# Causal mask of the prompt attention moved from a Vector add to a TensorE accumulation step

A Trainium2 kernel in raw Bass, reviewed for correctness before it was run.

## The reference

~~~python
import jax, jax.numpy as jnp
from jax import lax
import numpy as np
D_MODEL = 1024
BATCH = 1
SEQ = 1024
DEPTH = 1
DEC_BATCH = 8
DEC_SEQ = 1
PAST_LEN = 2048
PAGE_SIZE = 128
MIX_WIDTH = D_MODEL
MLA_WIDTH = D_MODEL // 2
GLA_WIDTH = MIX_WIDTH - MLA_WIDTH
MLA_HEADS = 4
MLA_V = MLA_WIDTH // MLA_HEADS
MLA_NOPE = 128
MLA_ROPE = 64
Q_RANK = (3 * D_MODEL) // 8
KV_RANK = D_MODEL // 4
MLA_SCALE = (MLA_NOPE + MLA_ROPE) ** -0.5
ROPE_THETA = 10000.0
Q_BLOCK = 128
GLA_HEADS = 4
GLA_DV = GLA_WIDTH // GLA_HEADS
GLA_DK = GLA_DV // 2
GATE_RANK = 16
GATE_TAU = 16.0
GLA_CHUNK = 64
D_FF = 4 * D_MODEL
ALPHA = (2.0 * DEPTH) ** 0.25
BETA = (8.0 * DEPTH) ** -0.25
EPS = 1e-5
IN_SIZES = (Q_RANK, KV_RANK, MLA_ROPE, GLA_HEADS * GLA_DK, GLA_HEADS * GLA_DK,
            GLA_WIDTH, GATE_RANK, GLA_WIDTH)
IN_COLS = sum(IN_SIZES)
kernel_name = 'hymba_mla_gla_deepnorm_decode_step'
def rms_norm(x, g):
    xf = x.astype(jnp.float32)
    return (xf * lax.rsqrt(jnp.mean(xf * xf, -1, keepdims=True) + EPS) * g).astype(x.dtype)
def layer_norm(x, g, b):
    xf = x.astype(jnp.float32)
    mu = jnp.mean(xf, -1, keepdims=True)
    var = jnp.mean(jnp.square(xf - mu), -1, keepdims=True)
    return ((xf - mu) * lax.rsqrt(var + EPS) * g + b).astype(x.dtype)
def rope_tables(pos):
    inv = ROPE_THETA ** (-jnp.arange(0, MLA_ROPE, 2, dtype=jnp.float32) / MLA_ROPE)
    ang = pos.astype(jnp.float32)[:, None] * inv[None, :]
    return jnp.cos(ang), jnp.sin(ang)
def apply_rope(x, cos, sin):
    half = MLA_ROPE // 2
    x1, x2 = x[..., :half], x[..., half:]
    return jnp.concatenate([x1 * cos - x2 * sin, x2 * cos + x1 * sin], -1).astype(x.dtype)
def mixer_inputs(x, pos, w_in, q_norm, w_uq, kv_norm, w_uk, w_gate2, b_gate):
    B, T, _ = x.shape
    idx = np.cumsum(IN_SIZES)[:-1].tolist()
    cq, ckv, kr, gq, gk, gv, gr, gg = jnp.split(x @ w_in, idx, axis=-1)
    cos, sin = rope_tables(pos)
    q = (rms_norm(cq, q_norm) @ w_uq).reshape(B, T, MLA_HEADS, MLA_NOPE + MLA_ROPE)
    q_nope, q_rope = q[..., :MLA_NOPE], q[..., MLA_NOPE:]
    q_rope = apply_rope(q_rope, cos[:, None, :], sin[:, None, :])
    k_rope = apply_rope(kr, cos, sin)
    ckv = rms_norm(ckv, kv_norm)
    q_lat = jnp.einsum('bthn,rhn->bthr', q_nope, w_uk)
    gla_q = gq.reshape(B, T, GLA_HEADS, GLA_DK) * (GLA_DK ** -0.5)
    gla_k = gk.reshape(B, T, GLA_HEADS, GLA_DK)
    gla_v = gv.reshape(B, T, GLA_HEADS, GLA_DV)
    loga = jax.nn.log_sigmoid((gr @ w_gate2 + b_gate).astype(jnp.float32)) / GATE_TAU
    loga = loga.reshape(B, T, GLA_HEADS, GLA_DK)
    return q_lat, q_rope, ckv, k_rope, gla_q, gla_k, gla_v, loga, gg
def mla_prompt(q_lat, q_rope, ckv, krope):
    B, T = ckv.shape[:2]
    key_pos = jnp.arange(T)
    def block(i):
        start = i * Q_BLOCK
        qs = lax.dynamic_slice_in_dim(q_lat, start, Q_BLOCK, axis=1)
        qr = lax.dynamic_slice_in_dim(q_rope, start, Q_BLOCK, axis=1)
        s = (jnp.einsum('bqhr,bkr->bhqk', qs, ckv)
             + jnp.einsum('bqhe,bke->bhqk', qr, krope)).astype(jnp.float32) * MLA_SCALE
        qpos = start + jnp.arange(Q_BLOCK)
        s = jnp.where(key_pos[None, :] <= qpos[:, None], s, -jnp.inf)
        p = jax.nn.softmax(s, axis=-1).astype(ckv.dtype)
        return jnp.einsum('bhqk,bkr->bqhr', p, ckv)
    o = lax.map(block, jnp.arange(T // Q_BLOCK))
    return jnp.moveaxis(o, 0, 1).reshape(B, T, MLA_HEADS, KV_RANK)
def mla_sample(q_lat, q_rope, c_past, kr_past, c_new, kr_new):
    T = c_new.shape[1]
    s_past = jnp.einsum('bthr,bsr->bhts', q_lat, c_past) + jnp.einsum('bthe,bse->bhts', q_rope, kr_past)
    s_new = jnp.einsum('bthr,bur->bhtu', q_lat, c_new) + jnp.einsum('bthe,bue->bhtu', q_rope, kr_new)
    tri = jnp.arange(T)[:, None] >= jnp.arange(T)[None, :]
    s_new = jnp.where(tri, s_new.astype(jnp.float32), -jnp.inf)
    s = jnp.concatenate([s_past.astype(jnp.float32), s_new], -1) * MLA_SCALE
    p = jax.nn.softmax(s, axis=-1).astype(c_new.dtype)
    P = c_past.shape[1]
    return (jnp.einsum('bhts,bsr->bthr', p[..., :P], c_past)
            + jnp.einsum('bhtu,bur->bthr', p[..., P:], c_new))
def gla_prompt(q, k, v, loga):
    B, T = q.shape[:2]
    N = T // GLA_CHUNK
    def chunks(a):
        return a.reshape(B, N, GLA_CHUNK, a.shape[2], a.shape[3]).transpose(0, 3, 1, 2, 4).astype(jnp.float32)
    qf, kf, vf, g = chunks(q), chunks(k), chunks(v), chunks(loga)
    b = jnp.cumsum(g, axis=3)
    b_last = b[..., -1:, :]
    q_t = qf * jnp.exp(b)
    k_t = kf * jnp.exp(-b)
    k_h = kf * jnp.exp(b_last - b)
    tri = jnp.arange(GLA_CHUNK)[:, None] >= jnp.arange(GLA_CHUNK)[None, :]
    A = jnp.where(tri, jnp.einsum('bhnid,bhnjd->bhnij', q_t, k_t), 0.0)
    o_intra = jnp.einsum('bhnij,bhnjv->bhniv', A, vf)
    kv_chunk = jnp.einsum('bhnjd,bhnjv->bhndv', k_h, vf)
    decay = jnp.exp(b_last[..., 0, :])
    def step(S, inp):
        dec, kv = inp
        return dec[..., None] * S + kv, S
    S0 = jnp.zeros((B, GLA_HEADS, GLA_DK, GLA_DV), jnp.float32)
    S_fin, S_prev = lax.scan(step, S0, (jnp.moveaxis(decay, 2, 0), jnp.moveaxis(kv_chunk, 2, 0)))
    S_prev = jnp.moveaxis(S_prev, 0, 2)
    o = o_intra + jnp.einsum('bhnid,bhndv->bhniv', q_t, S_prev)
    o = o.transpose(0, 2, 3, 1, 4).reshape(B, T, GLA_HEADS, GLA_DV)
    return o, S_fin
def gla_recurrent(S0, q, k, v, loga):
    xs = tuple(jnp.moveaxis(a.astype(jnp.float32), 1, 0) for a in (q, k, v, loga))
    def step(S, inp):
        qt, kt, vt, gt = inp
        S = jnp.exp(gt)[..., None] * S + kt[..., :, None] * vt[..., None, :]
        return S, jnp.einsum('bhd,bhdv->bhv', qt, S)
    S_fin, o = lax.scan(step, S0.astype(jnp.float32), xs)
    return jnp.moveaxis(o, 0, 1), S_fin
def mixer_output(o_lat, gla_o, gg, w_uv, gla_norm, w_out, dtype):
    B, T = gg.shape[:2]
    mla = jnp.einsum('bthr,rhv->bthv', o_lat, w_uv).reshape(B, T, MLA_WIDTH)
    gla = rms_norm(gla_o.astype(dtype), gla_norm) * jax.nn.silu(gg.reshape(B, T, GLA_HEADS, GLA_DV))
    return jnp.concatenate([mla, gla.reshape(B, T, GLA_WIDTH)], -1) @ w_out
def post_block(x, mix, ln1_g, ln1_b, w1, w2, ln2_g, ln2_b):
    x = layer_norm(ALPHA * x + mix, ln1_g, ln1_b)
    h = jnp.square(jax.nn.relu(x @ w1)) @ w2
    return layer_norm(ALPHA * x + h, ln2_g, ln2_b)
def setup_inputs(seed: int = 0) -> dict:
    key = jax.random.key(seed)
    ks = jax.random.split(key, 24)
    n_pages = PAST_LEN // PAGE_SIZE
    n_used = DEC_BATCH * n_pages
    n_phys = n_used + n_used // 4
    nrm = jax.random.normal
    f32 = jnp.float32
    L = DEPTH
    page_table = jax.random.permutation(ks[5], n_phys)[:n_used].reshape(DEC_BATCH, n_pages).astype(jnp.int32)
    return {
        'x_prompt': nrm(ks[0], (BATCH, SEQ, D_MODEL), f32),
        'x_sample': nrm(ks[1], (DEC_BATCH, DEC_SEQ, D_MODEL), f32),
        'cache_ckv': nrm(ks[2], (L, n_phys, PAGE_SIZE, KV_RANK), f32),
        'cache_krope': nrm(ks[3], (L, n_phys, PAGE_SIZE, MLA_ROPE), f32),
        'state_gla': 0.5 * nrm(ks[4], (L, DEC_BATCH, GLA_HEADS, GLA_DK, GLA_DV), f32),
        'page_table': page_table,
        'w_in': nrm(ks[6], (L, D_MODEL, IN_COLS), f32) * D_MODEL ** -0.5,
        'mla_q_norm': 1.0 + 0.02 * nrm(ks[7], (L, Q_RANK), f32),
        'mla_w_uq': nrm(ks[8], (L, Q_RANK, MLA_HEADS * (MLA_NOPE + MLA_ROPE)), f32) * Q_RANK ** -0.5,
        'mla_kv_norm': 1.0 + 0.02 * nrm(ks[9], (L, KV_RANK), f32),
        'mla_w_uk': nrm(ks[10], (L, KV_RANK, MLA_HEADS, MLA_NOPE), f32) * KV_RANK ** -0.5,
        'mla_w_uv': nrm(ks[11], (L, KV_RANK, MLA_HEADS, MLA_V), f32) * (BETA * KV_RANK ** -0.5),
        'gla_w_gate2': nrm(ks[12], (L, GATE_RANK, GLA_HEADS * GLA_DK), f32) * GATE_RANK ** -0.5,
        'gla_b_gate': 0.1 * nrm(ks[13], (L, GLA_HEADS * GLA_DK), f32),
        'gla_norm': 1.0 + 0.02 * nrm(ks[14], (L, GLA_DV), f32),
        'w_out': nrm(ks[15], (L, MIX_WIDTH, D_MODEL), f32) * (BETA * MIX_WIDTH ** -0.5),
        'ln1_g': 1.0 + 0.02 * nrm(ks[16], (L, D_MODEL), f32),
        'ln1_b': 0.02 * nrm(ks[17], (L, D_MODEL), f32),
        'mlp_w1': nrm(ks[18], (L, D_MODEL, D_FF), f32) * (BETA * D_MODEL ** -0.5),
        'mlp_w2': nrm(ks[19], (L, D_FF, D_MODEL), f32) * (BETA * D_FF ** -0.5),
        'ln2_g': 1.0 + 0.02 * nrm(ks[20], (L, D_MODEL), f32),
        'ln2_b': 0.02 * nrm(ks[21], (L, D_MODEL), f32),
    }
def reference(x_prompt, x_sample, cache_ckv, cache_krope, state_gla, page_table,
              w_in, mla_q_norm, mla_w_uq, mla_kv_norm, mla_w_uk, mla_w_uv,
              gla_w_gate2, gla_b_gate, gla_norm, w_out, ln1_g, ln1_b,
              mlp_w1, mlp_w2, ln2_g, ln2_b):
    DB, T_new = x_sample.shape[:2]
    pos_p = jnp.arange(x_prompt.shape[1], dtype=jnp.int32)
    pos_s = PAST_LEN + jnp.arange(T_new, dtype=jnp.int32)
    xp, xs = x_prompt, x_sample
    ckv_p_l, kr_p_l, S_p_l, ckv_s_l, kr_s_l, S_s_l = [], [], [], [], [], []
    for l in range(DEPTH):
        proj = (w_in[l], mla_q_norm[l], mla_w_uq[l], mla_kv_norm[l], mla_w_uk[l],
                gla_w_gate2[l], gla_b_gate[l])
        q_lat, q_rope, ckv, krope, gq, gk, gv, ga, gg = mixer_inputs(xp, pos_p, *proj)
        o_lat = mla_prompt(q_lat, q_rope, ckv, krope)
        gla_o, S_p = gla_prompt(gq, gk, gv, ga)
        mix = mixer_output(o_lat, gla_o, gg, mla_w_uv[l], gla_norm[l], w_out[l], xp.dtype)
        xp = post_block(xp, mix, ln1_g[l], ln1_b[l], mlp_w1[l], mlp_w2[l], ln2_g[l], ln2_b[l])
        ckv_p_l.append(ckv)
        kr_p_l.append(krope)
        S_p_l.append(S_p.astype(state_gla.dtype))
        q_lat, q_rope, ckv, krope, gq, gk, gv, ga, gg = mixer_inputs(xs, pos_s, *proj)
        c_past = cache_ckv[l][page_table].reshape(DB, -1, KV_RANK)
        kr_past = cache_krope[l][page_table].reshape(DB, -1, MLA_ROPE)
        o_lat = mla_sample(q_lat, q_rope, c_past, kr_past, ckv, krope)
        gla_o, S_s = gla_recurrent(state_gla[l], gq, gk, gv, ga)
        mix = mixer_output(o_lat, gla_o, gg, mla_w_uv[l], gla_norm[l], w_out[l], xs.dtype)
        xs = post_block(xs, mix, ln1_g[l], ln1_b[l], mlp_w1[l], mlp_w2[l], ln2_g[l], ln2_b[l])
        ckv_s_l.append(ckv)
        kr_s_l.append(krope)
        S_s_l.append(S_s.astype(state_gla.dtype))
    return (xp, xs, jnp.stack(ckv_p_l), jnp.stack(kr_p_l), jnp.stack(S_p_l),
            jnp.stack(ckv_s_l), jnp.stack(kr_s_l), jnp.stack(S_s_l))
_drawn_inputs = setup_inputs
def setup_inputs(seed=0):
    import zlib
    import numpy as np
    out = dict(_drawn_inputs(seed))
    spreads = {}
    factors = {'cache_ckv': 7.721,
     'cache_krope': 8.0,
     'mla_q_norm': 8.0,
     'mla_w_uk': 2.968,
     'gla_norm': 25.905,
     'ln1_g': 7.692,
     'ln1_b': 7.842,
     'ln2_g': 8.718,
     'ln2_b': 8.11}
    for name, (base, spread) in spreads.items():
        noise = np.random.default_rng([zlib.crc32(name.encode()), seed]).standard_normal(out[name].shape)
        drawn = base * np.exp(spread * noise) if base else spread * noise
        out[name] = __import__('jax').numpy.asarray(drawn.astype(out[name].dtype))
    for name, factor in factors.items():
        out[name] = (out[name] * factor).astype(out[name].dtype)
    return out
~~~

## The kernel before

This version passed the check below.

Parts that the change does not touch are left out, as marked.

~~~python
from contextlib import ExitStack
import concourse.bass as bass
from concourse import mybir
ALU = mybir.AluOpType
ACT = mybir.ActivationFunctionType
AX = mybir.AxisListType
F32 = mybir.dt.float32
F32R = mybir.dt.float32r
U32 = mybir.dt.uint32
I32 = mybir.dt.int32
P = 128
D = 1024
TP, NB = 1024, 8
T = TP + NB
BLK = T // 3
KD = D // P
TT = TP // P + 1
QR, KVR, ROPE, NOPE = 384, 256, 64, 128
HEADS, DK, DV, GR = 4, 64, 128, 16
CH = 64
NCH = TP // CH
PAST, PAGE = 2048, 128
PAGES = PAST // PAGE
N_PHYS = NB * PAGES + NB * PAGES // 4
DFF = 4096
ALPHA = 2.0 ** 0.25
EPS = 1e-5
SCALE = (NOPE + ROPE) ** -0.5
NEG = -1.0e30
OFF = dict(cq=0, ckv=384, kr=640, gq=704, gk=960, gv=1216, gr=1728, gg=1744)
TILES = [("cq", OFF["cq"] + P * i) for i in range(3)] + [("ckv", OFF["ckv"] + P * i) for i in range(2)]
# ... lines 32 to 34 left out
NT = len(TILES)
ROW_CQ, ROW_CKV, ROW_KR, ROW_GQ, ROW_GK, ROW_GV, ROW_GG = 0, 3, 5, 6, 8, 10, 14
def tile_rows(m):
    return ROPE + GR if m == ROW_KR else P
PG = 8
NU = NB * PAGES // PG
PW = 2 * PAGE + PAGE // 2 + KVR
CONST_COLS = {}
# ... lines 43 to 47 left out
CONST_W = _at
def tok(t):
    return (t * P, P) if t < TP // P else (TP, NB)
def hymba_step(nc, a, out, scratch, zs, hvs, w2s):
    with ExitStack() as ctx:
        def sem(name):
            return ctx.enter_context(nc.semaphore(name))
        def sb(at, name, shape, dt=F32):
            assert at % 8 == 0, name
            with nc.sbuf_tensor(name + "_below", [P, at], F32):
                with nc.sbuf_tensor(name, shape, dt) as t:
                    return t
        psum = ctx.enter_context(nc.psum_tensor("psum", [P, 8, 512], F32))
# ... lines 61 to 63 left out
        PERSIST = 8 + CONST_W + 40 + NB * PAGES
        mixT = sb(PERSIST, "mixT", [P, KD, T])
        AREA = PERSIST + KD * T
        def const(name, rows=P):
            c, w = CONST_COLS[name]
            return consts[0:rows, c:c + w]
# ... lines 70 to 101 left out
        def plink(pool, ins):
            steps["pool"] += 1
            ins.then_inc(pool_step, 1)
            pool.wait_ge(pool_step, steps["pool"])
        def dlink(dve, ins):
            steps["dve"] += 1
            ins.then_inc(dve_step, 1)
# ... lines 109 to 122 left out
        STAGE_AT = at - 2 * T
# ... lines 124 to 152 left out
        GLA_IN = AREA + 28352
        assert at <= GLA_IN
        PAGE_RING = 2 * PG * PW
        KW = PW - KVR
        kpages = sb(GLA_IN, "k_pages", [P, 2, PG, KW])
        vpages = sb(GLA_IN + 2 * PG * KW, "v_pages", [P, 2, PG, KVR])
        WUQ_AT = GLA_IN + PAGE_RING + T + 256
# ... lines 160 to 167 left out
        X_PARTS = [(b, h) for b in range(3) for h in range(2)]
# ... lines 169 to 180 left out
        SCORE_AT = {13 + 7 * u // 4: u for u in range(NU)}
        VALUE_AT = {p + 1: u for p, u in SCORE_AT.items()}
        GATE_AT, GATE_LN_AT = {23: 0, 25: 1, 27: 2, 30: 3, 32: 4}, 34
        X_MEAN_AT = {8: 0, 9: 1, 10: 2}
# ... lines 185 to 212 left out
        def sp_project(sp):
            def load_w(m):
# ... lines 215 to 217 left out
                M = tile_rows(m)
# ... lines 219 to 269 left out
        def pe_project(pe):
            for m in range(NT):
                M = tile_rows(m)
# ... lines 273 to 289 left out
        def act_project(act):
            for i in range(6):
                if i == 0:
                    split_hi(act, 0)
                act.wait_ge(x_loaded[i], 16)
                act.activation(x_part(xTh, i), x_part(xraw, i), ACT.Copy).then_inc(xh_done, 1)
                if i == 3:
                    split_hi(act, 1)
            for m in range(ROW_GG):
# ... lines 299 to 301 left out
                M = tile_rows(m)
                act.wait_ge(proj_mm, m + 1)
                if m <= ROW_KR:
                    dst = dcq[:, m, :] if m < ROW_CKV else dck[:, m - ROW_CKV, :] if m < ROW_KR else dkr[0:ROPE, :]
                    act.activation(dst, psum[0:min(M, ROPE) if m == ROW_KR else P, 3 * (m % 2) + 2, BLK - NB:BLK], ACT.Copy).then_inc(dc_done, 1)
                if m >= 2:
                    act.wait_ge(proj_stored[m % 2], 16 * (m // 2))
                act.activation(pstage[0:M, m % 2, :].rearrange("p (b c) -> p b c", b=3),
                               psum[0:M, 3 * (m % 2):3 * (m % 2) + 3, 0:BLK], ACT.Copy).then_inc(proj_out, 1)
                act_decode(act, 3 * m + 2)
            for s in range(SLOTS):
                act_slot(act, s)
        def split_hi(act, m):
            M = tile_rows(m)
            act.wait_ge(win_loaded[m % 2], 16 * (m // 2 + 1))
            if m >= 2:
                act.wait_ge(proj_mm, m - 1)
            act.activation(winh[:, m % 2, :, 0:M], w1raw[:, m % 2, :, 0:M], ACT.Copy).then_inc(winh_done, 1)
        def split_lo(dve, m):
            M = tile_rows(m)
# ... lines 322 to 521 left out
        def dve_decode(dve, p):
# ... lines 523 to 579 left out
            if p in SCORE_AT:
# ... lines 581 to 584 left out
                dlink(dve, dve.tensor_reduce(mcol[:, c:c + 1], ds.of(key)[:, 0:PG * 32], AX.X, ALU.max))
                dve.tensor_scalar(dbias[:, c:c + 1], mcol[:, c:c + 1], -SCALE, const("rowmask")[:, 0:1], ALU.mult, ALU.add).then_inc(bias_done, 1)
                ds.read(dve, key)
                if u >= 2:
# ... lines 589 to 623 left out
            if p == W4_AT:
                key = ("w4",)
                gb.wait(dve, key)
                dve.tensor_tensor(selw[:], gb.of(key)[:, 0:16].unsqueeze(2).unsqueeze(3).broadcast_to([P, NU, 8, HEADS]),
                                  const("sel4").unsqueeze(1).unsqueeze(1).broadcast_to([P, NU, 8, HEADS]), ALU.mult).then_inc(selw_done, 1)
                for k in range(2):
                    ins = dve.tensor_tensor(oe[:, k, :].rearrange("p (b h) -> p b h", h=HEADS), gb.of(key)[:, 16:48].rearrange("p (b h) -> p b h", h=HEADS),
# ... lines 631 to 658 left out
        G_EXTRA = {1: [("sn",)], 5: [("mT",)], 9: [("w4",)], 12: [("oM",)], 16: [("oT",)], 20: [("uv",)],
                   22: [("sk",)], 26: [("sv",)], 31: [("so", 0)], 32: [("so", 1)], 37: [("so", 2)], 38: [("so", 3)],
                   44: [("sO",)], 47: [("nk",)], 50: [("gT", 0), ("gT", 1)], 53: [("gT", t) for t in range(2, 5)]}
        SLOTS = 12 * (NT - ROW_GG)
# ... lines 663 to 705 left out
        NORM_A = 5
        NCOLS = (slice(0, 4 * NORM_A), slice(4 * NORM_A, 36))
# ... lines 708 to 760 left out
        def pe_gla_task(pe, key):
# ... lines 762 to 791 left out
            elif name == "O":
# ... lines 793 to 795 left out
                for h in range(HEADS):
                    pe.matmul(o[:, h * P:(h + 1) * P], am[:, i, h, :], gv[:, i, h * P:(h + 1) * P], start=True, stop=False)
                    mm = pe.matmul(o[:, h * P:(h + 1) * P], qt[:, i, h // 2, h % 2, :], hist[:, i, h // 2, :], start=False, stop=True)
            elif name == "gT":
                pe.wait_ge(gon_done, 1 if t < NORM_A else 2)
                for h in range(HEADS):
                    mm = pe.transpose(o[:, h * P:(h + 1) * P], gout[:, t, h * P:(h + 1) * P], ident)
            elif name == "sk":
                pe.wait_ge(gs_loaded, 16)
                for f in range(2):
                    pe.transpose(o[0:NB, f * P:(f + 1) * P], gs[:, 2 + f, :], ident)
                for f in range(2):
                    mm = pe.matmul(o[:, 256 + f * NB:256 + (f + 1) * NB], loga[0:NB, TT - 1, f * P:(f + 1) * P], ident[0:NB, 0:NB],
                                   start=True, stop=True)
            elif name == "sv":
                for h in range(HEADS):
                    mm = pe.transpose(o[0:NB, h * P:(h + 1) * P], gs[:, 4 + h, :], ident)
            elif name == "so":
                if t == 0:
# ... lines 815 to 833 left out
            elif name == "gTs":
                pe.wait_ge(osn_done, 1)
                for i in range(4):
                    mm = pe.transpose(o[:, i * P:(i + 1) * P], os_[:, i, :], ident)
            gb.full(mm)
        def pe_gla(pe):
# ... lines 840 to 874 left out
        def act_evacuate_gg(act, j):
            act.wait_ge(proj_mm, ROW_GG + j + 1)
            act.activation(mixT[:, 4 + j, :].rearrange("p (b c) -> p b c", b=3), psum[:, 3 * (j % 2):3 * (j % 2) + 3, 0:BLK],
                           ACT.Silu if j == 3 else ACT.Copy).then_inc(proj_out, 1)
        def act_slot(act, s):
            t, r = s // 6, s % 6
# ... lines 881 to 897 left out
            if r == 3 and t < 8:
                key = ("v", t)
                gb.wait(act, key)
                if t >= 2:
                    gb.wait(act, ("O", t - 2))
                gb.free(act.activation(gv[:, t % 2, :], gb.of(key), ACT.Copy), key)
            if r == 4 and t < 8:
                key = ("kh", t)
# ... lines 906 to 908 left out
                if t >= 2:
                    gb.wait(act, ("kv", t - 2))
                gb.free(act.activation(kh[:, t % 2, :, 0:4:3, :], gb.of(key)[:, 0:256].rearrange("p (f h c) -> p f h c", f=2, h=2), ACT.Copy), key)
            if s == 6 * NORM_A + 10:
                act_root(act, 0)
# ... lines 914 to 924 left out
            for task in G_EXTRA.get(s, ()):
# ... lines 926 to 930 left out
                elif task == ("sv",):
                    gb.wait(act, task)
                    gb.free(act.activation(gvs[:], gb.of(task)[0:NB, :], ACT.Copy), task)
        def act_ckv_squares(act, k):
            if k == 0:
# ... lines 936 to 948 left out
        def dve_slot(dve, s):
            t, r = s // 6, s % 6
            if r == 1:
                if 1 <= t <= 8:
# ... lines 953 to 958 left out
                    for h in range(HEADS):
                        ins = dve.copy_predicated(am[:, (t - 1) % 2, h, :], const("tilemask").bitcast(U32), gb.of(key)[:, h * P:(h + 1) * P])
                    gb.free(ins, key)
                if t < 8:
# ... lines 963 to 1088 left out
        def pool_gla(pool):
# ... lines 1090 to 1098 left out
            for r in range(2):
                pool.tensor_tensor(kz[r], ks[:].unsqueeze(1).broadcast_to([NB, 4, 256]), ident[0:NB, 4 * r:4 * r + 4].unsqueeze(2).broadcast_to([NB, 4, 256]),
                                   ALU.mult).then_inc(kz_done, 1)
        def newton(dve, y, v, tmp):
            dlink(dve, dve.tensor_tensor(tmp, y, y, ALU.mult))
            dlink(dve, dve.scalar_tensor_tensor(tmp, tmp, -0.5, v, ALU.mult, ALU.mult))
            dlink(dve, dve.scalar_tensor_tensor(y, tmp, 1.5, y, ALU.add, ALU.mult))
        at = AREA
        cqh, cql = (sb(at + i * 3 * TP, f"cq_{n}", [P, 3, TP], F32R) for i, n in enumerate(("hi", "lo"))); at += 6 * TP
# ... lines 1108 to 1112 left out
        V_AT = at
        vh, vl = (sb(at + i * 4096, f"v_{n}", [P, 8, 512], F32R) for i, n in enumerate(("hi", "lo"))); at += 8192
        LOOP_AT = at
        pth, ptl = (sb(at + i * 4096, f"pT_{n}", [P, 8, 512], F32R) for i, n in enumerate(("hi", "lo"))); at += 8192
        prow = sb(at, "p_rows", [P, 2, TP]); at += 2 * TP
        qo = [sb(at + i * TP, f"q_odd_{n}", [P, TP], F32R) for i, n in enumerate(("hi", "lo"))]; at += 2 * TP
        knh, knl = (sb(at + i * TP, f"kn_{n}", [P, TP], F32R) for i, n in enumerate(("hi", "lo"))); at += 2 * TP
        wuvh, wuvl = (sb(at + i * 1024, f"wuv_{n}", [P, 2, 512], F32R) for i, n in enumerate(("hi", "lo")))
        qe = [sb(at + i * TP, f"q_even_{n}", [P, TP], F32R) for i, n in enumerate(("hi", "lo"))]; at += 2 * TP
        qh, ql = (qo[0], qe[0]), (qo[1], qe[1])
        kn1h, kn3h = (sb(PERSIST + 2 * i * T, n, [P, TP], F32R) for i, n in enumerate(("kn_second_hi", "kn_last_hi")))
        kn1l = sb(PERSIST + 2 * T, "kn_second_lo", [P, TP], F32R)
        kn3l = sb(AREA + 3 * TP, "kn_last_lo", [P, TP], F32R)
        kn_hi, kn_lo = (knh, kn1h, knh, kn3h), (knl, kn1l, knl, kn3l)
        at = GLA_IN + PAGE_RING + T + 256 + TT * 256
        wqh, wql = (sb(at + i * 640, f"whead_{n}", [P, 5, P], F32R) for i, n in enumerate(("hi", "lo"))); at += 1280
        wqraw = sb(at, "whead_raw", [P, 5, P]); at += 640
        stat = sb(at, "softmax_stats", [P, 4, 8]); at += 32
        rvar, rstdc, rtmp = (sb(at + 16 * i, n, [P, 2, 8]) for i, n in enumerate(("rms_var", "rms_rstd", "rms_tmp"))); at += 48
        rqs, nrqs = (sb(at + 8 * i, n, [P, 8]) for i, n in enumerate(("q_scale", "q_scale_negative"))); at += 16
        assert at <= 53200
        cqraw = sb(V_AT + 128, "cq_raw", [P, 3, TP])
        krd, krs = (sb(V_AT + 128 + n * TP, name, [P, TP]) for n, name in ((4, "krope_twice"), (5, "krope_swapped")))
        assert V_AT + 128 + 6 * TP <= STAGE_AT
        at = STAGE_AT + 2 * T
        assert V_AT + 8 * TP <= at
        ckraw = sb(at + T, "ckv_raw", [P, 2, TP]); at += T + 2 * TP
        wrraw = sb(at, "wqrope_raw", [P, 2, 3, P]); at += 768
        wrh, wrl = (sb(at + i * 768, f"wqrope_{n}", [P, 2, 3, P], F32R) for i, n in enumerate(("hi", "lo"))); at += 1536
        assert at <= GLA_IN + 16 * P
        xr = sb(GLA_IN + 16 * P, "q_rope_in", [P, 2, TP])
        ntmp = sb(GLA_IN + 16 * P + 2 * TP, "rope_tmp", [P, TP])
        cksq = [mixT[:, 1 + 2 * r, 0:TP] for r in range(2)]
        rope = [mixT[:, 1 + 2 * r, 0:TP] for r in range(2)]
        M_TASKS = [("bc", 0), ("bc", 1)]
        for pr in range(2):
            M_TASKS += [("qr", pr, 0), ("qr", pr, 1)] + [("nq",)] * pr + [("qs", pr, 0), ("qs", pr, 1)]
        M_TASKS += [("v", t) for t in range(8)]
        mb = Banks("mla_setup_bank", list(range(6)), M_TASKS)
        cq_loaded, ck_loaded = sem("mla_cq_loaded"), sem("mla_ckv_loaded")
        kr_loaded, KR_BASE, rope_loaded, ROPE_BASE, wr_loaded, WR_BASE = gr_loaded, 48, s_const, 32, duq_loaded, 32
        cksq_done, cqsq_done, cqsum_done, rv_done, rr_done, rk_done, rq_done = (sem("mla_" + n) for n in (
            "ckv_squares", "cq_squares", "cq_squares_summed", "rms_var", "rms_root", "rstd_k", "rstd_q"))
        mh_done, ml_done, cks_done, rows_stored, dnew_stored = (sem("mla_" + n) for n in ("hi", "lo", "ckv_scaled", "latent_stored", "new_latent_stored"))
        qs_stacked, QS_BASE = dnew_stored, 32
        kr_done, qx_done, qrope_done = sem("krope_done"), sem("qrope_in"), sem("qrope_done")
        C2 = [slice(b * 512, b * 512 + 512) for b in range(2)]
        SPLITS = ["wr", "cq0", "cq1", "cq2", "ck0", "ck1", "uv", "q0", "kr", "q1"] + [f"v{t}" for t in range(8)]
        def split_parts(name):
            if name == "wr":
                return wrh[:], wrl[:], wrraw[:], None
            if name == "uv":
                return wuvh[:], wuvl[:], uvd[:], None
            if name[:2] == "ck":
                k = int(name[2])
                return ckh[:, k], ckl[:, k], ckraw[:, k], None
            if name[:2] == "cq":
                k = int(name[2])
                return cqh[:, k], cql[:, k], cqraw[:, k], cols[:, QN + k:QN + k + 1]
            if name == "kr":
                return krh[:], krl[:], krd[:], None
            if name[0] == "q":
                i = int(name[1])
                return qrs[:, 2 * i], qrl[i][:], xr[:, i], None
            t = int(name[1])
            return vh[:, t], vl[:, t], mb.of(("v", t)), None
        def hi_of(act, name):
            h, _, s, g = split_parts(name)
            if name in ("q0", "q1"):
                i, hh = int(name[1]), half(1)
                act.activation(qrs[hh, 2 * i + 1], xr[hh, i], ACT.Copy)
            if g is None:
                act.activation(h, s, ACT.Copy).then_inc(mh_done, 1)
            else:
                act.activation(h, s, ACT.Copy, scale=g).then_inc(mh_done, 1)
        def lo_of(dve, name):
            h, l, s, g = split_parts(name)
# ... lines 1190 to 1247 left out
        HEAD = (1, 3, 0, 2)
# ... lines 1249 to 1255 left out
        def pe_norm_sums(pe, o, squares):
            for t in range(8):
                mm = pe.matmul(o[:, t:t + 1], squares[:, t * P:(t + 1) * P], const("ones")[:, 0:1], start=True, stop=True)
            return mm
        def pe_rope_in(pe, pr):
# ... lines 1261 to 1263 left out
        def pe_rope_swap(pe, pr):
            for b in range(2):
                mb.begin(pe, ("qs", pr, b))
                pe.wait_ge(qx_done, 2 * pr + b + 1)
                mb.full(pe.matmul(mb.of(("qs", pr, b)), const("swap"), xr[:, pr, C2[b]], start=True, stop=True))
        def pe_mla_in(pe):
            pe.wait_ge(proj_out, NT)
            pe.wait_ge(rk_done, 1)
            for b in range(2):
                mb.begin(pe, ("bc", b))
                for j in range(4):
                    t = 4 * b + j
                    mm = pe.matmul(mb.of(("bc", b))[:, j * P:(j + 1) * P], rstdc[:, 0, t:t + 1].broadcast_to([P, P]), ident, start=True, stop=True)
                mb.full(mm)
            split(pe, "cq2")
# ... lines 1279 to 1284 left out
            mb.begin(pe, ("nq",))
            pe.wait_ge(cqsum_done, 2)
            mb.full(pe_norm_sums(pe, mb.of(("nq",)), cqsq[:, 0]))
            pe_rope_swap(pe, 1)
            gb.read(pe, ("gT", 7)), gb.read(pe, ("gTs",))
            split(pe, "ck1")
            pe_qk(pe, -1)
            split(pe, "uv")
            for t in range(8):
                mb.begin(pe, ("v", t))
                c = slice(t * P, (t + 1) * P)
                mb.full(passes(pe, mb.of(("v", t)), [((ckh[:, k, c], ckl[:, k, c]), (wuvh[:, k], wuvl[:, k])) for k in range(2)]))
        def act_root_rms(act, i):
            act.wait_ge(rv_done, i + 1)
            act.activation(rstdc[:, i, :], rvar[:, i, :], ACT.Abs_reciprocal_sqrt).then_inc(rr_done, 1)
        def act_mla_in(act):
            for k in range(2):
                act.wait_ge(cks_done, k + 1)
                hi_of(act, f"ck{k}")
            for k in range(3):
                act.activation(cqsq[:, k], cqraw[:, k], ACT.Square).then_inc(cqsq_done, 1)
            for b in range(2):
                rope_evacuate(act, 0, b)
            head_hi(act, 0)
            gb.wait(act, ("gT", 7))
            hi_of(act, "uv")
            for b in range(2):
                rope_evacuate(act, 1, b)
            act.wait_ge(qrope_done, 1)
            mb.wait(act, ("nq",))
            hi_of(act, "q0")
            act_root_rms(act, 1)
            act.wait_ge(gst_stored, 80)
            act_head_part(act, ("q", 0, 0))
            act_head_part(act, ("q", 0, 1))
            act.wait_ge(kr_done, 1)
            hi_of(act, "kr")
            act_head_part(act, ("k", 0, 0))
            act_head_part(act, ("k", 0, 1))
            act.wait_ge(qrope_done, 2)
            hi_of(act, "q1")
            act.wait_ge(rows_stored, 32)
            for t in range(8):
                mb.wait(act, ("v", t))
                hi_of(act, f"v{t}")
        def rope_evacuate(act, pr, b):
            mb.wait(act, ("qr", pr, b))
            mb.free(act.activation(xr[:, pr, C2[b]], mb.of(("qr", pr, b)), ACT.Copy), ("qr", pr, b))
            mb.read(act, ("qr", pr, b))
            act.sem_inc(qx_done, 1)
        def head_hi(act, h):
            act.wait_ge(wh_loaded, 32 * (h + 1))
            if h >= 1:
                wk.wait(act, ("k", h - 1, 1))
            act.activation(wqh[:], wqraw[:], ACT.Copy).then_inc(wh_hi, 1)
        def head_lo(dve, h):
            dve.wait_ge(wh_hi, h + 1)
# ... lines 1342 to 1371 left out
        def dve_krope(dve):
            dve.wait_ge(kr_loaded, KR_BASE + 96)
            dve.wait_ge(rope_loaded, ROPE_BASE + 32)
            dve.tensor_tensor(krd[:], krd[:], rope[0], ALU.mult)
            dlink(dve, dve.tensor_tensor(krs[:], krs[:], rope[1], ALU.mult))
            dve.tensor_tensor(krd[:], krd[:], krs[:], ALU.add).then_inc(kr_done, 1)
        def dve_mla_in(dve):
            dve.wait_ge(cqsq_done, 3)
            for k in (1, 2):
                ins = dve.tensor_tensor(cqsq[:, 0], cqsq[:, 0], cqsq[:, k], ALU.add)
                ins.then_inc(cqsum_done, 1)
                dve.wait_ge(cqsum_done, k)
            dve.wait_ge(rope_loaded, ROPE_BASE + 32)
            dve_rope(dve, 0)
# ... lines 1386 to 1405 left out
        UNITS = 8 * HEADS
# ... lines 1407 to 1414 left out
        HEAD_AT = {1: 1, 6: 2, 13: 3}
        W_TASKS = []
# ... lines 1417 to 1426 left out
        HI = [k for k in W_TASKS if k[0] != "pv"]
        def sc_view(u):
            i = u % 8
            w = max((i + 1) * P, 256)
            nb = 1 if w <= 512 else 2
            return psum[:, 2 * (u % 2):2 * (u % 2) + nb, 0:w // nb], nb, w // nb
        def sc_used(u):
            s, nb, w = sc_view(u)
            return s[:, :, 0:P] if u % 8 == 0 else s
        def blocks(u, g):
# ... lines 1437 to 1446 left out
        def act_head_part(act, key):
            wk.wait(act, key)
            dst = qh[key[1] % 2] if key[0] == "q" else kn_hi[key[1]]
            if key == ("k", 1, 0):
                act.wait_ge(qs_stacked, QS_BASE + 64)
            act.activation(dst[:, C2[key[2]]], wk.of(key), ACT.Copy).then_inc(wk_hi, 1)
        def dve_head_part(dve, key):
            h, c = key[1], C2[key[2]]
            dve.wait_ge(wk_hi, HI.index(key) + 1)
            hi, lo = (qh[h % 2], ql[h % 2]) if key[0] == "q" else (kn_hi[h], kn_lo[h])
            if key == ("k", 1, 0):
                dve.wait_ge(qs_stacked, QS_BASE + 64)
            wk.free(dve.tensor_tensor(lo[:, c], wk.of(key), hi[:, c].bitcast(F32), ALU.subtract), key)
        def act_qk(act, v):
            for key in qk_tasks(v):
                act_head_part(act, key)
        def dve_qk(dve, v):
            for key in qk_tasks(v):
                dve_head_part(dve, key)
        def pe_mla(pe):
            def scores(v):
                h, i = v // 8, v % 8
                if i == 0:
                    wk.read(pe, ("k", h, 1))
                    wk.read(pe, ("k", h, 0))
                    wk.read(pe, ("q", h, 1)), wk.read(pe, ("q", h, 0))
                    if h == 0:
                        split(pe, "kr")
                        mb.read(pe, ("v", 7)), mb.read(pe, ("v", 6))
                    if h < 2:
                        pe.wait_ge(qs_stacked, QS_BASE + 32 * (h + 1))
                if v >= 2:
                    pe.wait_ge(ex_done, v - 1)
                s, nb, w = sc_view(v)
                qc = slice(i * P, (i + 1) * P)
                for p in range(nb):
                    kc = slice(p * w, (p + 1) * w)
                    passes(pe, s[:, p, :], [((qh[h % 2][:, qc], ql[h % 2][:, qc]), (kn_hi[h][:, kc], kn_lo[h][:, kc]))], stop=False)
                    pe.matmul(s[:, p, :], qrs[:, HEAD[h], qc], krh[:, kc], start=False, stop=False)
                    mm = pe.matmul(s[:, p, :], qrs[:, HEAD[h], qc], krl[:, kc], start=False, stop=True)
                mm.then_inc(sc_full, 1)
            def values(u):
                h, hf = u // 8, u % 8 // 4
                key = ("pv", h, hf)
                tp.read(pe, (u, len(range(1 + (u % 8 >= 4))) - 1))
                if hf:
                    tp.read(pe, (u, 0))
                wk.begin(pe, key)
                for j in range(4 * hf + 4):
                    q0 = max(0, j - 4 * hf) * P
                    for n, (vv, pp) in enumerate(((vh, pth), (vh, ptl), (vl, pth))):
                        mm = pe.matmul(wk.of(key)[:, q0:512], vv[:, j, HEAD[h] * P:(HEAD[h] + 1) * P], pp[:, j, q0:512],
                                       start=(j == 0 and n == 0), stop=(j == 4 * hf + 3 and n == 2))
                wk.full(mm)
            def out_early(i, ms, u):
                pe.wait_ge(ex_done, u + 1)
                pe.wait_ge(mx_lo, i + 1)
                pe.wait_ge(wo_lo, i + 1)
                for m in ms:
                    out_matmul(pe, 0, m, i)
            def probabilities_T(u):
                pe.wait_ge(pn_done, u + 1)
                for g in range(1 + (u % 8 >= 4)):
                    tp.begin(pe, (u, g))
                    for j in blocks(u, g):
                        mm = pe.transpose(tp.of((u, g))[:, (j % 4) * P:(j % 4 + 1) * P], prow[:, u % 2, j * P:(j + 1) * P], ident)
                    tp.full(mm)
            for v in range(UNITS + 3):
# ... lines 1515 to 1533 left out
        def act_mla(act):
            def probabilities_hi(u):
                for g in range(1 + (u % 8 >= 4)):
                    tp.wait(act, (u, g))
                    act.activation(pt_cols(pth, u, g), tp_cols(u, g), ACT.Copy).then_inc(tp_hi, 1)
            for v in range(UNITS + 2):
                exp_first = v % 4 == 2
# ... lines 1541 to 1555 left out
                act_qk(act, v)
                if v in HEAD_AT:
                    head_hi(act, HEAD_AT[v])
                if v in WO_HI_AT:
                    wout_hi(act, WO_HI_AT[v])
                if v in MIX_HI_AT:
                    mix_first_hi(act, MIX_HI_AT[v])
        def dve_mla(dve):
            def evacuate(u):
                h, hf = u // 8, u % 8 // 4
                key = ("pv", h, hf)
                wk.wait(dve, key)
                wk.free(dve.tensor_copy(mixT[:, HEAD[h], hf * 512:hf * 512 + 512], wk.of(key)), key)
            for v in range(UNITS + 3):
                if v < UNITS:
                    s, nb, w = sc_view(v)
                    i = v % 8
                    dve.wait_ge(sc_full, v + 1)
                    diag = s[:, 0, 0:P] if i == 0 else s[:, nb - 1, w - P:w]
                    dlink(dve, dve.tensor_tensor(diag, diag, const("causal"), ALU.add))
                    dlink(dve, dve.tensor_reduce(stat[:, v % 4, 0:1], sc_used(v), AX.XY, ALU.max))
                    dve.tensor_scalar(stat[:, v % 4, 1:2], stat[:, v % 4, 0:1], nrqs[:, i:i + 1], None, ALU.mult).then_inc(nb_done, 1)
                u = v - 1
                if 0 <= u < UNITS:
                    dve.wait_ge(ex_done, u + 1)
                    dlink(dve, dve.reciprocal(stat[:, u % 4, 3:4], stat[:, u % 4, 2:3]))
                    c = slice(0, (u % 8 + 1) * P)
                    dve.tensor_scalar(prow[:, u % 2, c], prow[:, u % 2, c], stat[:, u % 4, 3:4], None, ALU.mult).then_inc(pn_done, 1)
                if v == 26:
                    wout_lo(dve, 0)
                if v == 30:
                    wout_lo(dve, 1)
                if v == UNITS + 2:
                    wout_lo(dve, 2)
                    for i in (2, 3):
                        mix_first_lo(dve, i)
                    wout_lo(dve, 3)
                    mix_first_lo(dve, 4)
# ... lines 1594 to 1616 left out
        WO_SLOTS, WO_HI_AT, MIX_HI_AT, MIX_LO_AT = 4, {28: 1, 30: 2}, {27: 0, 29: 1}, {28: 0, 30: 1}
        K_ORDER = [4, 5, 6, 7, *HEAD]
        NBK = 4
        BW, TH = T // 4, T // 2
        C4 = [slice(b * BW, (b + 1) * BW) for b in range(NBK)]
        XHALF = [slice(0, 4), slice(4, 8)]
# ... lines 1623 to 1626 left out
        MIX_AT = AREA + WO_SLOTS * D + KD * 2 * D
# ... lines 1628 to 1637 left out
        RING_AT = AREA + 28880
        sq1 = sb(RING_AT + 4096, "z_squares", [P, KD, BW])
        XV_AT = dict(t2=4112, t3=8240, t1=12368, t4=16496, b22=20624, b11=35208, b21=39336)
# ... lines 1641 to 1652 left out
        WO_BASE = [16 * (NT // 2)] * 2 + [16] * 2
# ... lines 1654 to 1665 left out
        VAR_BANK = psum[:, 7, 0:BW]
        BOTH_1 = [("b11", 0), ("b21", 0), ("b11", 1), ("b21", 1)]
        XV_HI = {v: i + 1 for i, v in enumerate(BOTH_1 + [("b22", 0), ("t1", 0), ("t3", 0), ("t2", 0), ("t1", 1),
                                                         ("t2", 1), ("b22", 1), ("t3", 1), ("t4", 0), ("t4", 1)])}
        XV_LO = {v: i + 1 for i, v in enumerate(BOTH_1 + [("b22", 0), ("t1", 0), ("t2", 0), ("t1", 1), ("t2", 1),
                                                         ("t3", 0), ("t3", 1), ("t4", 0), ("t4", 1), ("b22", 1)])}
        XT = {v: i + 1 for i, v in enumerate([("t1", 0), ("t3", 0), ("t2", 0), ("t1", 1), ("t2", 1), ("t3", 1), ("t4", 0), ("t4", 1)])}
# ... lines 1673 to 1730 left out
        def ln_var(pe, b):
            pe.wait_ge(qsum_done, b + 1)
            if b:
                pe.wait_ge(t_done, 2 * b)
            pe.matmul(VAR_BANK, const("ones"), qsum[:], start=True, stop=True).then_inc(var_mm, 1)
        def pe_out(pe):
            for i in range(2):
# ... lines 1738 to 1763 left out
        def wout_hi(act, i):
            act.wait_ge(wo_loaded[i % WO_SLOTS], WO_BASE[i % WO_SLOTS] + 16 * (i // WO_SLOTS + 1))
            raw_i = woraw[:, i % WO_SLOTS, :]
            alink(act, act.activation(wojunk[:, i, 0, :], raw_i, ACT.Copy, scale=-1.0 / D, accum_out=wosum[:, i:i + 1]))
            act.activation(wohl[:, i, 0, :], raw_i, ACT.Identity, bias=wosum[:, i:i + 1]).then_inc(wo_hi, 1)
        def wout_lo(dve, i):
# ... lines 1770 to 1772 left out
        def mix_first_hi(act, i):
            k = K_ORDER[i]
            act.activation(mix_first[0][:, k, :], mixT[:, k, C4[0]], ACT.Copy).then_inc(mx_hi, 1)
        def mix_first_lo(dve, i):
            k = K_ORDER[i]
            dve.wait_ge(mx_hi, i + 1)
            dve.tensor_tensor(mix_first[1][:, k, :], mixT[:, k, C4[0]], mix_first[0][:, k, :].bitcast(F32), ALU.subtract).then_inc(mx_lo, 1)
        def act_out(act):
            def mix_hi(b):
                act.activation(mixs[b % 2][0][:], mixT[:, :, C4[b]], ACT.Copy).then_inc(mx_hi, 1)
            for i in range(2, KD):
                if i == 6:
# ... lines 1785 to 1856 left out
        def x_hi(act, v, s):
# ... lines 1858 to 1865 left out
            if (v, s) == ("t4", 0):
                act.wait_ge(mwa_lo, PRE)
            act.activation(xvh[v][:, :, xv_cols(s)], xv_source(v, s), ACT.Copy).then_inc(xv_hi, 1)
        def x_lo(dve, v, s):
            dve.wait_ge(xv_hi, XV_HI[v, s])
# ... lines 1871 to 1996 left out
        NP, NE = DFF // (2 * P), 4
        NW = NP - 2
        AHEAD = NE
# ... lines 2000 to 2007 left out
        SEQ = [(0, "P1"), (1, "P1"), (0, "P2"), (2, "P1"), (1, "P2"), (3, "P1"), (2, "P2"), (3, "P2")]
        PRE = len(SEQ)
# ... lines 2010 to 2014 left out
        NPROD = len(SEQ)
        AT = {c: i for i, c in enumerate(SEQ)}
        TURN1 = AT[1, turn_order(1)[0]]
        assert TURN1 == PRE + 6
        X_OF = dict(P1="b11", P2="b21", P3="b22", P4="t4", P5="t1", P6="t2", P7="t3")
        EARLY_SLOT = {0: 2, 1: 0, 2: 1, 3: 2}
        EARLY_Z = {0: 27, 1: 30, 2: 32}
# ... lines 2022 to 2065 left out
        def w1_hi(act, i):
# ... lines 2067 to 2077 left out
            else:
                act.wait_ge(ws_done, 4 * n + {"P5": 1, "P6": 2, "P7": 3, "P3": 4}[p])
            act.activation(ring(w1vh, i), w1_source(i), ACT.Copy).then_inc(mwa_hi, 1)
        def w1_lo(dve, i):
            dve.wait_ge(mwa_hi, i + 1)
# ... lines 2083 to 2159 left out
        def first_out(act, n):
            act.wait_ge(pa_mm, AT[n, "P1"] + 1)
            u = u1h[:, min(n, NE - 1), 0, :]
            if n >= NE:
                act.wait_ge(u_c_done, u2_at(n - 1))
            act.activation(two(u), slot(slot_of(n, "P1")), ACT.Copy).then_inc(u1_c11_done, 1)
        def hv_free(eng, n):
            if n >= 2:
# ... lines 2168 to 2369 left out
        ORDER = ["P1", "P6", "P7", "P5", "P4", "P2", "P3"]
        GROUPS = [(0, 2), (2, 4), (6, 4), (10, 4)]
        STEPS = [(g, p) for g in range(len(GROUPS)) for p in ORDER]
        NS = len(STEPS)
        LAST7 = NS - 7
        H_OF = dict(P1=HV_B11, P2=HV_B21, P3=HV_B22, P4=HV_T4, P5=HV_B12, P6=HV_T2, P7=HV_T3)
        WS_OF = dict(P6=0, P3=1, P7=2, P5=3)
        WRAW_OF = dict(P1=0, P2=1, P4=3)
        ACC_OF = dict(P2=0, P4=1, P3=2, P5=3, P1=4, P6=5, P7=6)
        VR_AT = [AREA + 35208, AREA + 4112, AREA + 12368]
        vhh, vhl, vwh, vwl = ([sb(at_r + off, f"step_{n}{i}", [P, w], F32R) for i, at_r in enumerate(VR_AT)]
                              for n, off, w in (("hid_hi", 0, 4 * TH), ("hid_lo", 4 * TH, 4 * TH), ("w2_hi", 8 * TH, 2048), ("w2_lo", 8 * TH + 2048, 2048)))
        STAGE = [AREA, PERSIST + 4 * T + 8]
        stw = [sb(at_s, f"step_w2_raw{i}", [P, 2048]) for i, at_s in enumerate(STAGE)]
        sth = [sb(at_s + 2048, f"step_hid_raw{i}", [P, 4 * TH]) for i, at_s in enumerate(STAGE)]
        FIRST = [PERSIST + 4 * T, AREA, AREA + 2056]
# ... lines 2386 to 2397 left out
        ST_BASE = PAGES_IN + 16 * (NP // 2)
# ... lines 2399 to 2435 left out
        def act_prep(act, x):
# ... lines 2437 to 2441 left out
            else:
                act.wait_ge(y_mm, PB + 4 * (x - 2))
            act.activation(vhh[r][:, 0:TH * G], hs[:, 0:TH * G], ACT.Copy).then_inc(pb_hi, 1)
            act.activation(vwh[r][:, 0:512 * G], ws[:, 0:512 * G], ACT.Copy).then_inc(pb_hi, 1)
        def dve_prep_h(dve, x):
            G, r, (ws, hs) = group_of(x)[1], var_of(x), staging(x)
# ... lines 2448 to 2477 left out
        def act_steps(act):
            for x in range(NS):
# ... lines 2480 to 2486 left out
                if step_copied(x):
                    for d in range(4):
                        act.wait_ge(y_mm, PB + 4 * x + d + 1)
                        act.activation(two(acc_of(p)[:, d, :]), slot(d), ACT.Copy).then_inc(y_copied, 1)
        def dve_steps(dve):
            A = {p: acc_of(p) for p in ORDER}
            Z_OF = {"P5": 1, "P3": 2, "P4": 3, "P2": 4}
# ... lines 2494 to 2553 left out
        NC = 4
# ... lines 2555 to 2560 left out
        YSTAT_AT = AREA + 20624 + 24 * TH
# ... lines 2562 to 2564 left out
        HC_BASE, WC_BASE = PB + 2 * NS, PB + 2 * NS + NC
# ... lines 2566 to 2580 left out
        def hid_split_hi(act):
            act.wait_ge(sq_done, 4 * NP)
            act.wait_ge(y_mm, PB + 4 * (NS - 2))
            for k in range(NC):
                act.activation(two(hch[:, k, :]), hid_tile(k), ACT.Copy).then_inc(pb_hi, 1)
            act.wait_ge(st_loaded[0], ST_BASE + 32 * (NS // 2) + 16)
            act.wait_ge(pb_lo, PB + 2 * NS)
# ... lines 2588 to 2602 left out
        VAR_BANKS = [6, 7]
        SCALED = {(b, m): i for b in (1, 2, 3) for m, i in ((4, (0,)), (5, (1, 2)), (6, (3, 4)))}
# ... lines 2605 to 2617 left out
        def pool_y_sums(pool):
# ... lines 2619 to 2631 left out
            step_free(pool, NS - 2, 3)
            part(0, range(4), False).then_inc(ysum_done, 1)
            step_free(pool, NS - 1, 3)
            part(1, range(4), False).then_inc(ysum_done, 1)
        def y_means(pe, h):
            pe.wait_ge(ysum_done, h + 1)
# ... lines 2638 to 2641 left out
            for b in (2 * h, 2 * h + 1):
                pe.matmul(y_bank(b), const("ones"), ysum[:, C4[b]], start=True, stop=True).then_inc(ymean_mm, 1)
        def last_var(pe, b):
            pe.wait_ge(qsum_done, B1 + b + 1)
# ... lines 2646 to 2758 left out
        SP = [sp_project, sp_mla_in, sp_mla, sp_out, sp_hidden, sp_steps, sp_last]
        PE = [pe_project, pe_gla, pe_mla_in, pe_mla, pe_out, pe_hidden, pe_steps, pe_last]
        AC = [act_project, act_gla, act_mla_in, act_mla, act_out, act_hidden, act_steps, act_last]
        DV_ = [dve_gla_early, dve_project, dve_gla, dve_mla_in, dve_mla, dve_out, dve_hidden, dve_steps, dve_last]
# ... lines 2763 to 2813 left out
_OUTS = dict(
    y_T=(D, T), ckv_T=(KVR, TP), krope_T=(ROPE, TP), gla_prompt=(1, 1, HEADS, DK, DV),
    ckv_sT=(KVR, NB), krope_sT=(ROPE, NB), gla_sample=(1, NB, HEADS, DK, DV))
def kernel(x_prompt, x_sample, cache_ckv, cache_krope, state_gla, page_table, w_in, mla_q_norm, mla_w_uq,
# ... lines 2818 to 2853 left out
    a = {k: nc.dram_tensor("in_" + k, v.shape, mybir.dt.from_np(v.dtype), kind="ExternalInput").ap()
         for k, v in arrays.items()}
    out = {k: nc.dram_tensor("out_" + k, s, F32, kind="ExternalOutput").ap() for k, s in _OUTS.items()}
    scratch = nc.dram_tensor("scratch", (NT, P, T), F32, kind="Internal").ap()
    zs = nc.dram_tensor("z_rows", (P, KD, T), F32, kind="Internal").ap()
    hvs = nc.dram_tensor("hid_rows", (DFF // (2 * P), P, 7 * T // 2), F32, kind="Internal").ap()
    w2s = nc.dram_tensor("w2_sums", (DFF // (2 * P) - 2, P, 4, 512), F32, kind="Internal").ap()
# ... lines 2861 to 2869 left out
~~~

## The change

The prompt-attention score loop adds the causal mask on the PE instead of with a VectorE read-modify-write of PSUM. Float32r copies of the identity and the 128x128 mask are made once by ScalarE during MLA setup. Each score unit then accumulates `identr.T @ causalr` onto its diagonal block inside the open matmul group. This takes one PSUM instruction and one same-engine link off VectorE's path per unit; the "masks ready" signal reuses the `cqsum_done` semaphore rather than taking a new one.

~~~diff
--- before.py
+++ after.py
@@ -1129,8 +1129,9 @@
         wqraw = sb(at, "whead_raw", [P, 5, P]); at += 640
         stat = sb(at, "softmax_stats", [P, 4, 8]); at += 32
         rvar, rstdc, rtmp = (sb(at + 16 * i, n, [P, 2, 8]) for i, n in enumerate(("rms_var", "rms_rstd", "rms_tmp"))); at += 48
         rqs, nrqs = (sb(at + 8 * i, n, [P, 8]) for i, n in enumerate(("q_scale", "q_scale_negative"))); at += 16
+        identr, causalr = (sb(at + P * i, n, [P, P], F32R) for i, n in enumerate(("ident_r", "causal_r"))); at += 2 * P
         assert at <= 53200
         cqraw = sb(V_AT + 128, "cq_raw", [P, 3, TP])
         krd, krs = (sb(V_AT + 128 + n * TP, name, [P, TP]) for n, name in ((4, "krope_twice"), (5, "krope_swapped")))
         assert V_AT + 128 + 6 * TP <= STAGE_AT
@@ -1154,8 +1155,9 @@
         cksq_done, cqsq_done, cqsum_done, rv_done, rr_done, rk_done, rq_done = (sem("mla_" + n) for n in (
             "ckv_squares", "cq_squares", "cq_squares_summed", "rms_var", "rms_root", "rstd_k", "rstd_q"))
         mh_done, ml_done, cks_done, rows_stored, dnew_stored = (sem("mla_" + n) for n in ("hi", "lo", "ckv_scaled", "latent_stored", "new_latent_stored"))
         qs_stacked, QS_BASE = dnew_stored, 32
+        masks_in, MASKS_IN = cqsum_done, 4
         kr_done, qx_done, qrope_done = sem("krope_done"), sem("qrope_in"), sem("qrope_done")
         C2 = [slice(b * 512, b * 512 + 512) for b in range(2)]
         SPLITS = ["wr", "cq0", "cq1", "cq2", "ck0", "ck1", "uv", "q0", "kr", "q1"] + [f"v{t}" for t in range(8)]
         def split_parts(name):
@@ -1305,8 +1307,10 @@
                 act.activation(cqsq[:, k], cqraw[:, k], ACT.Square).then_inc(cqsq_done, 1)
             for b in range(2):
                 rope_evacuate(act, 0, b)
             head_hi(act, 0)
+            act.activation(identr[:], ident, ACT.Copy).then_inc(masks_in, 1)
+            act.activation(causalr[:], const("causal"), ACT.Copy).then_inc(masks_in, 1)
             gb.wait(act, ("gT", 7))
             hi_of(act, "uv")
             for b in range(2):
                 rope_evacuate(act, 1, b)
@@ -1470,8 +1474,9 @@
                     wk.read(pe, ("k", h, 1))
                     wk.read(pe, ("k", h, 0))
                     wk.read(pe, ("q", h, 1)), wk.read(pe, ("q", h, 0))
                     if h == 0:
+                        pe.wait_ge(masks_in, MASKS_IN)
                         split(pe, "kr")
                         mb.read(pe, ("v", 7)), mb.read(pe, ("v", 6))
                     if h < 2:
                         pe.wait_ge(qs_stacked, QS_BASE + 32 * (h + 1))
@@ -1482,8 +1487,11 @@
                 for p in range(nb):
                     kc = slice(p * w, (p + 1) * w)
                     passes(pe, s[:, p, :], [((qh[h % 2][:, qc], ql[h % 2][:, qc]), (kn_hi[h][:, kc], kn_lo[h][:, kc]))], stop=False)
                     pe.matmul(s[:, p, :], qrs[:, HEAD[h], qc], krh[:, kc], start=False, stop=False)
+                    if p == nb - 1:
+                        d = 0 if i == 0 else w - P
+                        pe.matmul(s[:, p, d:d + P], identr[:], causalr[:], start=False, stop=False)
                     mm = pe.matmul(s[:, p, :], qrs[:, HEAD[h], qc], krl[:, kc], start=False, stop=True)
                 mm.then_inc(sc_full, 1)
             def values(u):
                 h, hf = u // 8, u % 8 // 4
@@ -1570,10 +1578,8 @@
                 if v < UNITS:
                     s, nb, w = sc_view(v)
                     i = v % 8
                     dve.wait_ge(sc_full, v + 1)
-                    diag = s[:, 0, 0:P] if i == 0 else s[:, nb - 1, w - P:w]
-                    dlink(dve, dve.tensor_tensor(diag, diag, const("causal"), ALU.add))
                     dlink(dve, dve.tensor_reduce(stat[:, v % 4, 0:1], sc_used(v), AX.XY, ALU.max))
                     dve.tensor_scalar(stat[:, v % 4, 1:2], stat[:, v % 4, 0:1], nrqs[:, i:i + 1], None, ALU.mult).then_inc(nb_done, 1)
                 u = v - 1
                 if 0 <= u < UNITS:
~~~

## The check

The check is the build for the chip, then a run in the instruction-level simulator with its race detector on. The run must end, and the outputs must be finite and agree with the reference within bounds. The ways it can end:

A. it passes
B. a data race: two accesses to the same memory (SBUF, PSUM or DRAM) that nothing orders, a PSUM bank conflict among them
C. a semaphore race: a wait that different increments can meet, or an increment or clear that is not ordered with a wait and can change what the wait sees
D. deadlock or hang: instructions wait on each other for ever, whether the build finds the cycle, the simulator stops, or the run times out
E. NaN or inf turns up in an output or on the way
F. wrong values: finite, but they differ from the reference by more than the check allows
G. a read of memory that was never written or still holds another tile's data, or an access out of bounds
H. the build refuses the kernel: no space, an operand or instruction that the hardware rules do not allow, or a check of the builder such as low-precision accumulation
I. the chip stops the program with an error

## The review, before the run

**Mask arithmetic.** `identr.T @ causalr` gives `causal[q, k]`, the orientation the removed `tensor_tensor` used. The block matches the old `diag`. For i=0, w=256 and d=0. For i=1, d=128. For i=4, nb=2, w=320 and d=192 in the last bank. Float32r rounding leaves the mask near -1e30, products with zero are ±0, and nothing overflows. Safe.

**PSUM group.** `passes(..., stop=False)` opens the group over all w columns of the bank. The mask matmul has `start=False` on columns already written, and the `krl` matmul closes the group. By the Trainium skill's PSUM page, a matmul without the first flag adds where the written bit is set. Safe.

**Operands.** Both copies are written by `ACT.Copy` into F32R tiles. A 128-column float32r matmul already occurs in `values` when `q0` is 384. Safe.

**Space.** The new tiles end at GLA_IN + 15080 = AREA + 43432. The `b21` operand at AREA + 39336 with 4128 words already ends at AREA + 43464, so the assert very probably holds. Earlier tenants of these 256 words cannot all be seen, which leaves a small risk. Later tenants come after `sc_full`, since the mask matmul precedes the `mm` that increments it.

**Readers of the scores.** VectorE still waits for `sc_full` at v+1 before the reduce. ScalarE's exp still follows `nb_done`, which comes after that reduce. Dropping the PSUM write removes an access and adds none.

**Semaphore, the least trusted place.** `masks_in, MASKS_IN = cqsum_done, 4` gives one semaphore two producers.
- VectorE increments it twice in `dve_mla_in`, and after each add it runs `dve.wait_ge(cqsum_done, k)` for k=1, 2.
- PE runs `pe.wait_ge(cqsum_done, 2)` before the `nq` sums.
- ScalarE now adds two increments after `head_hi(act, 0)`.

The total is 4, so `pe.wait_ge(masks_in, MASKS_IN)` is exact. The waits for 1 and 2 are exact only if ScalarE's increments come after those waits, or at least after the VectorE increments that those waits count.

Before the two copies, ScalarE waits for these things:
- `cks_done`. VectorE's sums wait for `cqsq_done` at 3, which ScalarE raises only after this, so it cannot order the sums first.
- Banks `("qr", 0, 0)` and `("qr", 0, 1)`, filled by PE. They need the `cq2` split, whose low half VectorE must finish before `dve_mla_in`, because `dve_rope(dve, 0)` depends on it. PE fills these banks before its wait for `nq`.
- `wh_loaded` at 32, a weight load with no visible tie to the sums.

None of these follows VectorE's additions. The waits that would order them come later in `act_mla_in`: `act.wait_ge(qrope_done, 1)` and `mb.wait(act, ("nq",))`.

So one VectorE increment plus one ScalarE increment can make 2, or both ScalarE increments can. The second add could then start before the first has landed, or PE could read `cqsq[:, 0]` before the sum is complete.

Timing does not separate the two sides either. After the last square, ScalarE has two 512-column evacuations, one 640-column copy and two 128-column copies, about 2 to 3 µs with fixed costs. VectorE has two 1024-element fp32 adds at 1x, about 1.2 µs each. The two sides finish at about the same time.

**Deadlock.** All four increments happen without depending on PE's wait for 4, which comes at the first score unit. No cycle.

**Constants.** ScalarE reads `ident` and `causal` long after the constants loaded; PE has used `ident` by then, and ScalarE has waited on PE. Probably safe.

Chances: A 17%, B 8%, C 66%, D 1%, E 1%, F 2%, G 2%, H 3%, I 0%.

Forecast: C

## The result

The version failed with a semaphore race.

~~~text
SemaphoreRace: DVE (I-14845) waits for semaphore $193 mla_cq_squares_summed >= 1, which can be met by Activation (I-12839) (incremented it to 1) and also by DVE (I-14843) (incremented it to 3): on hardware the wait may pass after either.
~~~

## The repair

A later version passed the same check. Against the failing version:

~~~diff
--- before.py
+++ after.py
@@ -1150,19 +1150,19 @@
             M_TASKS += [("qr", pr, 0), ("qr", pr, 1)] + [("nq",)] * pr + [("qs", pr, 0), ("qs", pr, 1)]
         M_TASKS += [("v", t) for t in range(8)]
         mb = Banks("mla_setup_bank", list(range(6)), M_TASKS)
         cq_loaded, ck_loaded = sem("mla_cq_loaded"), sem("mla_ckv_loaded")
         kr_loaded, KR_BASE, rope_loaded, ROPE_BASE, wr_loaded, WR_BASE = gr_loaded, 48, s_const, 32, duq_loaded, 32
         cksq_done, cqsq_done, cqsum_done, rv_done, rr_done, rk_done, rq_done = (sem("mla_" + n) for n in (
             "ckv_squares", "cq_squares", "cq_squares_summed", "rms_var", "rms_root", "rstd_k", "rstd_q"))
         mh_done, ml_done, cks_done, rows_stored, dnew_stored = (sem("mla_" + n) for n in ("hi", "lo", "ckv_scaled", "latent_stored", "new_latent_stored"))
         qs_stacked, QS_BASE = dnew_stored, 32
-        masks_in, MASKS_IN = cqsum_done, 4
+        masks_in, MASKS_IN = cqsq_done, 5
         kr_done, qx_done, qrope_done = sem("krope_done"), sem("qrope_in"), sem("qrope_done")
         C2 = [slice(b * 512, b * 512 + 512) for b in range(2)]
         SPLITS = ["wr", "cq0", "cq1", "cq2", "ck0", "ck1", "uv", "q0", "kr", "q1"] + [f"v{t}" for t in range(8)]
         def split_parts(name):
             if name == "wr":
                 return wrh[:], wrl[:], wrraw[:], None
             if name == "uv":
                 return wuvh[:], wuvl[:], uvd[:], None
             if name[:2] == "ck":
~~~

## Why

The fault is the line `masks_in, MASKS_IN = cqsum_done, 4`. It gives the semaphore `mla_cq_squares_summed` a second producer, although lower values of the same semaphore already had a meaning.

Before the change only VectorE raised it, as far as the printed code shows. In `dve_mla_in`, each of the two adds into `cqsq[:, 0]` does `ins.then_inc(cqsum_done, 1)`, and each is followed by `dve.wait_ge(cqsum_done, k)` for k = 1 and 2. PE waits with `pe.wait_ge(cqsum_done, 2)` before it sums the squares. So 1 meant that the first add was complete, and 2 meant that both were.

The change adds two ScalarE increments, one on each mask copy after `head_hi(act, 0)`. The total becomes 4, so `pe.wait_ge(masks_in, MASKS_IN)` is exact. The waits for 1 and 2 are not, because they hold only if ScalarE's increments come after them or after the VectorE increments that they count.

No printed line imposes that order. ScalarE raises `cqsq_done` three times with its squares, then runs `rope_evacuate` twice, `head_hi(act, 0)` and the mask copies. VectorE starts its adds after `dve.wait_ge(cqsq_done, 3)`. From that point the two engines run side by side. ScalarE's waits that follow VectorE's later work, such as `act.wait_ge(qrope_done, 1)`, come after the copies in its program.

The message fits this count.
- The only printed VectorE wait for 1 is the one at k = 1, so I-14845 is that wait.
- The second add stands behind that wait, so I-14843, which raised the value to 3, must be the first add.
- I-12839 on Activation raised the value to 1. The step to 2 must then be the other mask copy.

In the simulated order, both ScalarE increments thus landed before the first add completed. The count of 1 that the wait looks for came from a mask copy, which says nothing about VectorE's first add.

The repair is one line, `masks_in, MASKS_IN = cqsq_done, 5`. `cqsum_done` goes back to VectorE's two increments, so its waits for 1 and 2 have one meaning each.

The mask copies now count on `cqsq_done`, which ScalarE already raised three times. All five printed increments come from one engine in program order: three squares, then two copies. The third is always the last square, so `dve.wait_ge(cqsq_done, 3)` keeps its meaning, and 5 is reached only after both copies. This is a cure and not a silencing, because no printed wait on either semaphore can be met by an increment from the wrong work.

The rest of the change stands unaltered in the version that passed: the `identr` and `causalr` tiles, the mask matmul in the open group and the removal of the VectorE add. None of them has to do with this fault.

The evidence does not settle whether PE's wait for 2 also passed early in the failing run. The message names only VectorE's wait for 1. It also does not show what values the outputs would have had.

## On a chip

It could do harm: nothing in the printed code keeps both mask copies from raising the semaphore to 2 before the adds finish, and PE could then sum an incomplete `cqsq[:, 0]`, giving wrong q-norm scales. The second VectorE add would also lose its ordering behind the first, and the Trainium skill's "VectorE: DVE Perf Modes" page reports stale same-engine reads when no semaphore separates two ops, though not for a pair of adds like this one. This rests on the code and that page; no chip run is shown.

## The review in hindsight

The review was right in both cause and letter. The deciding step was to refuse the exact total of 4 as proof and ask of the lower waits: "The waits for 1 and 2 are exact only if ScalarE's increments come after those waits." It then listed what ScalarE waits for before the copies and found that none of it follows VectorE's additions. Its case "or both ScalarE increments can" is the order that the message implies.

One real flaw is the timing estimate, "The two sides finish at about the same time." It counted VectorE's adds from the last square and assumed that VectorE was already idle at `dve.wait_ge(cqsq_done, 3)`, which was not checked. In the run, both ScalarE increments landed before even the first add completed. The forecast did not need the estimate, since the missing order was enough.

## What to carry to other kernels

When a new signal is put on an existing semaphore, check every wait already on it, not only the new one at the full total. A wait below the total is sound only if the increments that reach it are fixed by order, and a second engine's increments break that unless something fixes their place in that order too. If a semaphore is to be reused, look for one that the same engine already raises earlier in its own program, and check that no other engine and no DMA raises it, that its increments complete in program order, and that every wait on it still names the work it meant; the repair here moved the signal to such a semaphore, as far as the printed code shows, and passed the check.
